# A change to a kernel

A Trainium2 kernel in raw Bass. Each change is traced through the code before it is run; then its result is given, and at the end why.

## The inputs

From the reference program:

~~~python
D_MODEL = 1024
BATCH = 1
SEQ = 1024
DEPTH = 1
DEC_BATCH = 8
DEC_SEQ = 4
PAST_LEN = 512
PAGE_SIZE = 128
MIX_WIDTH = D_MODEL
GDN_WIDTH = MIX_WIDTH // 2
GDN_HEADS = 4
GDN_DK = GDN_WIDTH // GDN_HEADS
GDN_DV = GDN_WIDTH // GDN_HEADS
GDN_CONV = 4
GDN_CHUNK = 64
DIFF_WIDTH = MIX_WIDTH - GDN_WIDTH
DIFF_HEADS = 4
DIFF_DV = DIFF_WIDTH // DIFF_HEADS
DIFF_DQK = DIFF_DV // 2
Q_BLOCK = 128
D_FF = 2816
FFN_CONV = 3
EPS = 1e-6
COL_GDN_Z = 3 * GDN_WIDTH
COL_GDN_B = 4 * GDN_WIDTH
COL_GDN_A = COL_GDN_B + GDN_HEADS
COL_DIFF = COL_GDN_A + GDN_HEADS
IN_COLS = COL_DIFF + 3 * DIFF_WIDTH
kernel_name = 'hybrid_gdn_diffattn_step'
~~~

The reference program's inputs, by name, type and shape:

~~~text
x_prompt: float32 [1, 1024, 1024]
x_sample: float32 [8, 4, 1024]
state_gdn_conv: float32 [1, 8, 3, 1536]
state_gdn_S: float32 [1, 8, 4, 128, 128]
cache_k: float32 [1, 40, 128, 4, 128]
cache_v: float32 [1, 40, 128, 4, 128]
page_table: int32 [8, 4]
state_ffn_conv: float32 [1, 8, 2, 5632]
attn_norm_g: float32 [1, 1024]
w_in: float32 [1, 1024, 3592]
gdn_conv_w: float32 [1, 4, 1536]
gdn_A_log: float32 [1, 4]
gdn_dt_bias: float32 [1, 4]
gdn_out_norm_g: float32 [1, 128]
diff_q_norm_g: float32 [1, 64]
diff_k_norm_g: float32 [1, 64]
diff_lambda_q1: float32 [1, 64]
diff_lambda_k1: float32 [1, 64]
diff_lambda_q2: float32 [1, 64]
diff_lambda_k2: float32 [1, 64]
diff_subln_g: float32 [1, 128]
w_out: float32 [1, 1024, 1024]
ffn_norm_g: float32 [1, 1024]
w_up: float32 [1, 1024, 5632]
ffn_conv_w: float32 [1, 3, 5632]
ffn_conv_b: float32 [1, 5632]
w_down: float32 [1, 2816, 1024]
~~~

## The kernel

This version passes the check below. Parts that the changes do not touch are left out, as marked.

~~~python
import math
from contextlib import ExitStack
import concourse.bass as bass
from concourse import mybir
F32 = mybir.dt.float32
F32R = mybir.dt.float32r
BF16 = mybir.dt.bfloat16
I32 = mybir.dt.int32
ALU = mybir.AluOpType
ACT = mybir.ActivationFunctionType
AX = mybir.AxisListType
P = 128
D = 1024
KT = D // P
SEQ = 1024
NB = 8
NL = 4
NS = NB * NL
T = SEQ + NS
NG = 3
TG = T // NG
H = 4
DH = 128
HALF = 64
# ... lines 25 to 31 left out
PAGE = 128
NPG = 4
PAST = NPG * PAGE
# ... lines 35 to 38 left out
NT = SEQ // P
CREDIT = 2
# ... lines 41 to 51 left out
def r32(ap):
    return ap.bitcast(F32)
# ... lines 54 to 57 left out
class Memory:
    def __init__(self, nc, base=16512, limit=229344):
        self.nc, self.top, self.limit, self.held = nc, base, limit, ExitStack()
    def take(self, size):
        at = (self.top + 31) // 32 * 32
        self.top = at + size
        assert self.top <= self.limit, (self.top, self.limit)
        return at
    def at(self, name, shape, dt, offset):
        return self.nc.alloc_sbuf_tensor_at(name, shape, dt, offset=offset)
    def sb(self, name, shape, dt=F32):
        return self.at(name, shape, dt, self.take(math.prod(shape[1:]) * (2 if dt == BF16 else 4)))
    def ps(self, name, shape, dt=F32):
        return self.held.enter_context(self.nc.psum_tensor(name, shape, dt))
    def free(self):
        self.held.close()
def hybrid_step(nc, i, o):
    held = []
    def sem(name):
        held.append(nc.alloc_semaphore(name=name))
        return held[-1]
# ... lines 79 to 83 left out
    x_scratch = nc.dram_tensor("x_scratch", (P, KT, T), F32, kind="Internal").ap()
# ... lines 85 to 87 left out
    keep = Memory(nc)
    c = {
        "ident": keep.sb("ident", [P, P]),
# ... lines 91 to 100 left out
    feat = keep.at("feat", [P, 5 * H, T], F32, feat_at)
    ba = keep.sb("ba", [P, NT + 1, 2 * H])
    x_split = Memory(nc, keep.top)
    x_hi = x_split.sb("x_hi", [P, KT, T], F32R)
    x_lo = x_split.sb("x_lo", [P, KT, T], F32R)
    c["free"] = x_split.top
    c["buf_at"] = (keep.limit - 4 * 4 * G_BUF) // 32 * 32
# ... lines 108 to 113 stand in the diff
    assert c["limit"] <= c["buf_at"]
    held.extend(z_out)
    phase(delta_and_attention, i, o, c, feat, ba, key_in, at_scratch, dd_scratch, z_out)
    phase(sample_stage, i, o, c, feat, ba, key_in, z_scratch)
    o_split = Memory(nc, keep.top)
# ... lines 119 to 125 stand in the diff
def project_group(nc, out, g, w_hi, w_lo, x_hi, x_lo):
    for k in range(KT):
        for i, (w, x) in enumerate(((w_hi, x_hi), (w_hi, x_lo), (w_lo, x_hi))):
# ... lines 129 to 131 left out
def norm_and_projection(nc, i, o, c, feat, ba, x_hi, x_lo, x_scratch, z_scratch, z_out, sem):
    m = Memory(nc, c["free"], c["buf_at"])
    raw = [m.sb(f"win_raw{s}", [P, KT, P]) for s in range(2)]
    w_hi = [m.sb(f"win_hi{s}", [P, KT, P], F32R) for s in range(2)]
    w_lo = [m.sb(f"win_lo{s}", [P, KT, P], F32R) for s in range(2)]
# ... lines 137 to 149 left out
    sq = [m.at(f"head_sq{s}", [P, TG], F32, scale_at + 4 * TG * s) for s in range(2)]
# ... lines 151 to 161 left out
    x_in = [flat[:, t * D:(t + 1) * D] for t in range(NT + 1)]
# ... lines 163 to 183 left out
    loaded = [sem(f"win_loaded{s}") for s in range(2)]
    split_hi, split_lo = sem("win_split_hi"), sem("win_split_lo")
    projected, evacuated = sem("win_projected"), sem("win_evacuated")
    state_put, tail_kept = sem("g_state_put"), sem("g_tail_kept")
    tap0, taps, tap_step = sem("g_tap0"), sem("g_taps"), sem("g_tap_step")
    pads = sem("g_pads")
    ba_loaded, ba_split, ba_projected, ba_kept, ba_turned, ba_put = (
        sem(f"ba_{x}") for x in ("loaded", "split", "projected", "kept", "turned", "put"))
# ... lines 192 to 237 left out
    def bank(kind, x):
# ... lines 239 to 260 left out
    with nc.Block() as block:
        @block.sync
        def _(sp):
# ... lines 264 to 273 left out
            def load(n, s, col):
                sp.wait_ge(split_lo, done(n - 2))
                sp.dma_start(raw[s][:, :, :], w[:, :, bass.ds(col, P)]).then_inc(loaded[s], 16)
# ... lines 277 to 305 left out
        def _(pool):
# ... lines 307 to 336 left out
            def square(j):
# ... lines 338 to 356 left out
                hi, lo = hi_lo(j)
# ... lines 358 to 363 left out
        def _(act):
# ... lines 365 to 399 left out
            def high(n, s):
                act.wait_ge(loaded[s], high_loaded(n, s))
                act.wait_ge(projected, done(n - 2))
                nc.scalar.activation(w_hi[s][:, :, :], raw[s][:, :, :], ACT.Copy).then_inc(split_hi, 1)
# ... lines 404 to 508 left out
        def _(dve):
# ... lines 510 to 512 left out
            def low(n, s):
                dve.wait_ge(split_hi, done(n))
                nc.vector.tensor_tensor(w_lo[s][:, :, :], raw[s][:, :, :], r32(w_hi[s][:, :, :]),
                                        ALU.subtract).then_inc(split_lo, 1)
# ... lines 517 to 523 left out
                nc.vector.tensor_scalar(diag[t % 2][0:n, 0:n], c["ident"][0:n, 0:n], rstd[0:n, t:t + 1], None, ALU.mult
                                        ).then_inc(diag_made, 1)
# ... lines 526 to 663 left out
        def _(pe):
# ... lines 665 to 692 left out
            nc.tensor.transpose(psum[0][:, 0, 0:20], rows[:, :], c["ident"][0:20, 0:20]).then_inc(rows_turned, 1)
# ... lines 694 to 757 left out
            def sum_squares(j):
# ... lines 759 to 763 left out
                summed = halves_r if e else ones_r
                hi, lo = hi_lo(j)
# ... lines 766 to 798 left out
def chunk_masks(nc, m, sem, n, name):
    up = m.sb(f"{name}_up", [n, n])
# ... lines 801 to 844 left out
def delta_and_attention(nc, i, o, c, feat, ba, key_in, at_scratch, dd_scratch, z_out, sem):
# ... lines 846 to 854 left out
    AT, PT, kbg, kdec, vb, qg = (pair_of(n, W4) for n in ("c_AT", "c_PT", "c_kbg", "c_kdec", "c_vb", "c_qg"))
    e_row = [m.sb(f"c_e_row{s}", W4) for s in range(3)]
    AT_off = m.sb("c_AT_off", W4)
    ET, u, wT, vn, S_dec = (m.sb(f"c_{n}", W4) for n in ("ET", "u", "wT", "vn", "S_dec"))
# ... lines 859 to 865 left out
    up, far, ranks_made, emit_ranks = chunk_masks(nc, m, sem, P, "c")
# ... lines 867 to 880 left out
    scored, maxed, expd, inverted, weighted, scaled, mapped = (
        sem(f"a_{n}") for n in ("scored", "maxed", "expd", "inverted", "weighted", "scaled", "mapped"))
# ... lines 883 to 893 left out
    D_kept, DT_kept, decayed, vn_ready, S_done = (sem(f"c_{n}") for n in ("D_kept", "DT_kept", "decayed", "vn_ready", "S_done"))
# ... lines 895 to 897 left out
    NC = NT
# ... lines 899 to 936 left out
    def cols(h, b, at=0):
# ... lines 938 to 956 left out
    with nc.Block() as block:
# ... lines 958 to 1083 left out
                    mm = nc.tensor.matmul(chain[0][:, h * P:(h + 1) * P], beta(n)[:, h:h + 1].to_broadcast([P, P]), c["ident"][:, :],
                                          start=True, stop=True)
# ... lines 1086 to 1103 left out
                    mm = nc.tensor.transpose(side[:, h * P:(h + 1) * P], feat[:, H + h, toks(n)], c["ident"][:, :])
# ... lines 1105 to 1112 left out
                    mm = nc.tensor.transpose(side[:, h * P:(h + 1) * P], feat[:, 2 * H + h, toks(n)], c["ident"][:, :])
# ... lines 1114 to 1225 left out
                    mm = nc.tensor.transpose(turned_ps[:, j, :], e[a % NE][0][:, b * P:(b + 1) * P], c["ident"][:, :])
# ... lines 1227 to 1290 left out
        def _(act):
# ... lines 1292 to 1335 left out
            def keep_o(n):
                act.wait_ge(o_done, n + 1)
                bank = side if n < NC - 1 else chain[0]
# ... lines 1339 to 1369 left out
        def _(dve):
# ... lines 1371 to 1432 left out
            def next_state(n):
                dve.wait_ge(S_product, n + 1)
                dve.wait_ge(decayed, n + 1)
                nc.vector.tensor_tensor(S[(n + 1) % 2][:, :, :], heads(side[:, :]), S_dec[:, :, :], ALU.add).then_inc(S_done, 1)
            def maxima(a):
                n = (units[a][1] + 1) * P
                dve.wait_ge(scored, 2 * a + 2)
# ... lines 1440 to 1488 left out
            new_values(NC - 1)
# ... lines 1490 to 1505 stand in the diff
    gb = m.sb("s_gb", [P, 2])
    eg, nbeg, dec, o_sq, o_root = (m.sb(f"s_{n}", [P, 1]) for n in ("eg", "nbeg", "dec", "o_sq", "o_root"))
# ... lines 1508 to 1514 stand in the diff
    NR = H * RW
    NK = 3
# ... lines 1517 to 1523 stand in the diff
    zero16 = m.sb("p_zero16", [P, P], BF16)
    e = [m.sb(f"p_e{t}", [P, PAST + NS]) for t in range(NBT)]
# ... lines 1526 to 1533 left out
    sign_row = m.sb("p_sign_row", [1, P])
# ... lines 1535 to 1551 stand in the diff
    bank_a, bank_b = m.ps("s_bank_a", [P, 512]), m.ps("s_bank_b", [P, 512])
    key_ps = [m.ps(f"p_key_ps{x}", [P, 512]) for x in range(2)]
# ... lines 1554 to 1556 left out
    masks_ready, rows_ready, zero_made, pe_done = (sem(f"s_{n}") for n in ("masks_ready", "rows_ready", "zero_made", "pe_done"))
    act_done, dve_done, q_rows_put, decayed = (sem(f"s_{n}") for n in ("act_done", "dve_done", "q_rows_put", "decayed"))
    PE = {n: k + 1 for k, n in enumerate("first kv_turned A AA DT w vn qS o S0 S1 S2 S3 S4 S5 S6 S7 o_turned".split())}
    SC = {n: k + 1 for k, n in enumerate("gb e_row eg ET w o_sq o o_root".split())}
    DV = {n: k + 1 for k, n in enumerate(
        "fold w_zero q_zero far own arg dec KE AT PT nbeg kbg kdec vb I_AT A I_AA DT vn spread0 spread1 "
# ... lines 1563 to 1565 left out
    made, setup_ps, setup_sb, q_put = sem("p_made"), sem("p_setup_ps"), sem("p_setup_sb"), sem("p_q_put")
    key_turned, key_kept = ([sem(f"p_{n}{x}") for x in range(2)] for n in ("key_turned", "key_kept"))
# ... lines 1568 to 1573 stand in the diff
        sem(f"o_{x}") for x in ("squared", "sq_summed", "totalled", "rooted", "inverted", "hi_done", "lo_done", "spread", "normed", "gated"))
    few_squared, few_summed, few_rooted, few_inverted, few_normed = (
        sem(f"o_few_{x}") for x in ("squared", "summed", "rooted", "inverted", "normed"))
    def mine(h):
        return slice(h * NS, (h + 1) * NS)
    AT_EROW, AT_GB, AT_ROW, AT_LATER, AT_KK, AT_KQ = 0, P, P + NS, P + 2 * NS, P + 3 * NS, P + 4 * NS
    def first_cols(at, n=NS):
# ... lines 1581 to 1600 left out
        h, half = head_and_half(x)
# ... lines 1602 to 1607 left out
    with nc.Block() as block:
        @block.sync
        def _(sp):
            sp.dma_start(state[:, :, :], i["state_gdn_S"][0].rearrange("b h k v -> k (b h) v")).then_inc(state_in, 16)
            for b in range(NK, NB):
# ... lines 1613 to 1615 left out
                if b == NK:
                    sp.dma_start(v_new[:, :], o["v_sample"].rearrange("a b l h d -> (a b l) (h d)")).then_inc(vn_in, 16)
                    sp.dma_start(z_few[:, :, :], z_scratch[:, :, SEQ:T]).then_inc(z_few_in, 16)
                    sp.dma_start(zT, z_scratch[:, :, 0:SEQ]).then_inc(z_in, 16)
            for b in range(NV, NB):
                for x in range(2):
                    sp.wait_ge(key_turned[x], 2 * b)
# ... lines 1623 to 1630 stand in the diff
                pool.memset(t[:, :], fill).then_inc(masks_ready, 1)
            pool.wait_ge(masks_ready, 3)
            for t, n, fill in ((up, NS, 0.0), (far_wide, P, NEG)):
# ... lines 1634 to 1648 left out
            nc.gpsimd.tensor_tensor(row_g[:, :, :], over(up[:, :], 1, R), over(g_gate, 2, R), ALU.mult).then_inc(rows_ready, 1)
            nc.gpsimd.tensor_tensor(row_b[:, :, :], over(c["ident"][0:NS, 0:NS], 1, R), over(b_gate, 2, R), ALU.mult
                                    ).then_inc(rows_ready, 1)
            pool.memset(zero16[:, :], 0.0).then_inc(zero_made, 1)
            pool.memset(strip[:, :], 0.0).then_inc(strip_zero, 1)
            pool.memset(o_eps[:, :], DH * EPS).then_inc(strip_zero, 1)
            pool.wait_ge(strip_zero, 2)
            pool.memset(strip[:, 1:2], 1.0).then_inc(strip_made, 1)
# ... lines 1657 to 1659 left out
            for t in range(NBT):
                for x in range(2):
                    lo = x * HALF
# ... lines 1663 to 1683 left out
            pool.wait_ge(act_done, SC["e_row"])
            pool.wait_ge(dve_done, DV["q_zero"])
            nc.gpsimd.tensor_tensor(own_tokens(q_rows[:, :, :]), q.rearrange("p h (b l) -> p h b l", b=NB),
                                    e_row[:, :, :].rearrange("p h (b l) -> p h b l", b=NB), ALU.mult).then_inc(q_rows_put, 1)
# ... lines 1688 to 1719 left out
                    nc.tensor.matmul(first_cols(AT_GB + 1, 1)[mine(h), :], c["ident"][0:NS, 0:NS], b_gate[:, h:h + 1], start=True, stop=True)
# ... lines 1721 to 1732 left out
                        mm = nc.tensor.matmul(bank_b[mine(h), x * DH:(x + 1) * DH], rows[:, h, :], c["ident"][:, :], start=True, stop=True)
# ... lines 1734 to 1737 left out
                    mm = nc.tensor.matmul(bank_a[mine(h), 0:NS], AT[mine(h), :], c["ident"][mine(h), mine(h)], start=True, stop=True)
# ... lines 1739 to 1786 left out
                nc.tensor.transpose(bank_b[:, 0:P], o_rows[:, :], c["ident"][:, :]).then_inc(pe_done, 1)
# ... lines 1788 to 1793 left out
                    nc.tensor.transpose(fresh_ps[1][:, t * NS:(t + 1) * NS], maskT[:, t, :], c["ident"][0:NS, 0:NS])
# ... lines 1795 to 1834 left out
                    nc.tensor.transpose(score[t][:, j * P:(j + 1) * P], e[t][:, j * PAGE:(j + 1) * PAGE], c["ident"][:, :])
                nc.tensor.transpose(fresh_ps[t][0:NS, 0:P], e[t][:, PAST:PAST + NS], c["ident"][:, :]).then_inc(map_turned, 1)
# ... lines 1837 to 1850 left out
                    mm = nc.tensor.transpose(fresh_ps[t][:, h * P:(h + 1) * P], out_rows[t][:, h * DH:(h + 1) * DH], c["ident"][:, :])
# ... lines 1852 to 1922 left out
        def _(act):
            nc.scalar.preload_act_table(ACT.Exp)
            def square(g, t):
# ... lines 1926 to 1928 left out
                nc.scalar.activation(sq[t % SET][:, 0:width(g)], head_out[t][:, GROUPS[g]], ACT.Square).then_inc(squared, 1)
            def keep_keys(b, first=False):
                for h in (0, 2):
                    act.wait_ge(key_turned[0], 2 * b + h // 2 + 1)
                    if b >= 2 and h == 0:
                        act.wait_ge(scored, b - 1)
                    nc.scalar.copy(keyT[b % 2][:, h, :], key_ps[0][:, :]).then_inc(key_kept[0], 1)
# ... lines 1936 to 1944 left out
            def keep_out(t):
                act.wait_ge(multiplied, t + 1)
                nc.scalar.copy(out_rows[t], score[t][:, :]).then_inc(out_kept, 1)
            def root(g):
                act.wait_ge(sq_summed, NH * (g + 1))
# ... lines 1950 to 1953 left out
            def high(g):
                act.wait_ge(inverted, g + 1)
                if g >= 2:
                    act.wait_ge(spread_done, NH * (g - 1))
                nc.scalar.copy(roots_hi[g % 2][:, 0:width(g)], roots[:, 0:width(g)]).then_inc(hi_done, 1)
            keep_keys(0, first=True)
            act.wait_ge(pe_done, PE["first"])
            nc.scalar.copy(gb[:, :], first_cols(AT_GB, 2)).then_inc(act_done, 1)
            nc.scalar.activation(e_row[:, :, :], first_cols(AT_EROW, P).rearrange("p (h t) -> p h t", h=H), ACT.Exp).then_inc(act_done, 1)
# ... lines 1963 to 1970 left out
            for b in range(NB):
# ... lines 1972 to 1976 left out
                if b == SB:
                    nc.scalar.preload_act_table(ACT.Exp)
                if b + 1 < NB:
                    keep_keys(b + 1)
                if b < 2:
                    for t in range(SET):
                        square(b + 1, t)
                    high(b)
# ... lines 1985 to 2002 stand in the diff
            keep_out(0)
            nc.scalar.preload_act_table(ACT.Sqrt)
            act.wait_ge(act_done, SC["o"])
            nc.scalar.activation(o_root[:, :], o_sq[:, :], ACT.Sqrt, bias=o_eps[:, :], scale=1.0).then_inc(act_done, 1)
# ... lines 2007 to 2009 left out
            def root_few(t):
                act.wait_ge(few_summed, t + 1)
# ... lines 2012 to 2017 stand in the diff
            root_few(1)
        @block.vector
        def _(dve):
            def keep_keys(b, spreads=None):
                for h in range(H):
                    if h % 2:
                        dve.wait_ge(key_turned[1], 2 * b + h // 2 + 1)
                        if b >= 2 and h == 1:
                            dve.wait_ge(scored, b - 1)
                        nc.vector.tensor_copy(keyT[b % 2][:, h, :], key_ps[1][:, :]).then_inc(key_kept[1], 1)
# ... lines 2028 to 2030 left out
                nc.vector.tensor_reduce(out=fold[:, :], in_=c["ident"][:, :].rearrange("p (h t) -> p t h", h=H), axis=AX.X, op=ALU.add
                                        ).then_inc(dve_done, 1)
# ... lines 2033 to 2040 left out
            def delta_first():
                dve.wait_ge(act_done, SC["e_row"])
                dve.wait_ge(dve_done, DV["far"])
                nc.vector.scalar_tensor_tensor(out=ET[:, :], in0=first_cols(AT_ROW), scalar=gb[:, 0:1], in1=far[:, :],
                                               op0=ALU.subtract, op1=ALU.add).then_inc(dve_done, 1)
# ... lines 2046 to 2054 left out
            def delta_by_token():
                dve.wait_ge(pe_done, PE["kv_turned"])
                dve.wait_ge(dve_done, DV["nbeg"])
                for out, x, scale in ((kbg, 0, nbeg[:, :]), (kdec, 0, dec[:, :]), (vb, 1, gb[:, 1:2])):
                    nc.vector.tensor_scalar(out[:, :], bank_b[:, x * DH:(x + 1) * DH], scale, None, ALU.mult).then_inc(dve_done, 1)
                nc.vector.tensor_tensor(I_AT[:, :], fold[:, :], AT[:, :], ALU.subtract).then_inc(dve_done, 1)
# ... lines 2061 to 2069 left out
            def delta_new():
                dve.wait_ge(pe_done, PE["vn"])
                nc.vector.tensor_copy(vn[:, :], bank_b[:, 0:DH]).then_inc(dve_done, 1)
# ... lines 2073 to 2134 left out
            def low(g):
                n = width(g)
                dve.wait_ge(hi_done, g + 1)
                nc.vector.tensor_tensor(roots_lo[g % 2][:, 0:n], roots[:, 0:n], r32(roots_hi[g % 2][:, 0:n]), ALU.subtract
                                        ).then_inc(lo_done, 1)
# ... lines 2140 to 2151 left out
                nc.vector.tensor_copy(spread_r[:, x * SET:(x + 1) * SET, :], over(c["ident"][:, x:P:NS], 2, [P, SET, P])
                                      ).then_inc(spread_made, 1)
# ... lines 2154 to 2195 left out
            keep_map(1)
            add_rows(0)
# ... lines 2198 to 2203 stand in the diff
def output_and_mlp(nc, i, o, c, feat, o_hi, o_lo, o_at, feat_at, x_scratch, sem):
# ... lines 2205 to 2213 stand in the diff
    rstd = m.sb("h_rstd", [P, T])
    rows = m.sb("f_rows", [NRW, Q * P])
    x_hi = m.at("h_hi", [P, KT, T], F32R, feat_at + 4 * 3 * H * T)
    low_at = [feat_at + 4 * k * T for k in range(4)] + [m.take(4 * T) for k in range(4)]
    x_lo = [m.at(f"h_lo{k}", [P, T], F32R, low_at[k]) for k in range(KT)]
    square = [m.at(f"h_square{k}", [P, T], F32, low_at[k]) for k in range(KT)]
# ... lines 2220 to 2230 left out
    y_few = m.at("y_few", [NS, D], F32, feat_at)
    up = [m.ps(f"f_up{b}", [P, 512]) for b in range(4)]
    down = [m.ps(f"f_down{b}", [P, 512]) for b in range(4)]
    w_o = i["w_out"][0].rearrange("(k p) n -> p k n", p=P)
    w_u = i["w_up"][0].rearrange("(k p) n -> p k n", p=P)
    w_d = i["w_down"][0]
    loaded = [sem(f"w_loaded{s}") for s in range(2)]
    split_hi, split_lo = sem("w_split_hi"), sem("w_split_lo")
    unit_done, unit_kept = sem("unit_done"), sem("unit_kept")
    x_in, o_hi_done, o_lo_done = sem("x_in"), sem("w_o_hi_done"), sem("w_o_lo_done")
    squared, gathered, h_hi_done, h_lo_done = (sem(f"hn_{x}") for x in ("squared", "gathered", "hi_done", "lo_done"))
    totalled, rooted, inverted = (sem(f"hn_{x}") for x in ("totalled", "rooted", "inverted"))
    rows_in, rows_turned, rows_kept = sem("f_rows_in"), sem("f_rows_turned"), sem("f_rows_kept")
    pads, state_put, tail_kept = sem("f_pads"), sem("f_state_put"), sem("f_tail_kept")
    tap0, tap1, taps, activated = (sem(f"f_{x}") for x in ("tap0", "tap1", "taps", "activated"))
# ... lines 2246 to 2251 stand in the diff
    FIRST = NO * NG
    ND = KT * NG
    TURNS = FT // 2
# ... lines 2255 to 2264 stand in the diff
            def load(n, s, src):
                if not isinstance(n, int) or n >= 2:
                    sp.wait_ge(split_lo, done(n - 2))
                sp.dma_start(raw[s][:, :, :], src).then_inc(loaded[s], 16)
            def load_up(m_, s, p):
                load(NO + m_, s, w_u[:, :, bass.ds(p * P + s * FF, P)])
# ... lines 2271 to 2276 left out
                sp.dma_start(rows[NB * F_PAD + CF:NRW, :], i["ffn_conv_b"][:, a:b]).then_inc(rows_in, 16)
            def load_down(it):
# ... lines 2279 to 2285 stand in the diff
                if n % 2:
                    load_rows(n // 2)
            for k in range(2):
                load_up(k, k, 0)
# ... lines 2290 to 2299 left out
                    load_up(4 * it + k, k % 2, 2 * it + 1)
# ... lines 2301 to 2315 stand in the diff
            pool.sem_inc(tail_kept, CREDIT)
# ... lines 2317 to 2320 left out
            with pool.Fori(0, FT) as it:
                for s in range(2):
                    n, j = 2 * it + s, it + s * FT
                    pool.wait_ge(taps, done(n - 2))
# ... lines 2325 to 2327 left out
                for s in range(2):
                    n, j = 2 * it + s, it + s * FT
                    pool.wait_ge(unit_kept, RING + 1 + unit_of(n, 2))
                    nc.gpsimd.tensor_copy(tail[:, bass.ds(j, 1), 0:F_PAD], pre[s][:, SEQ:SEQ + F_PAD].unsqueeze(1))
                    nc.gpsimd.tensor_copy(tail[:, bass.ds(j, 1), F_PAD:F_TAIL].rearrange("p o (b r) -> p (o b) r", r=F_PAD),
# ... lines 2333 to 2353 stand in the diff
                nc.scalar.activation(x_hi[:, n, :], hT[:, n, :], ACT.Copy, scale=c["cols"][:, KT + n:KT + n + 1]).then_inc(h_hi_done, 1)
                if n < NO - 1:
                    high(n + 2, n % 2)
            act.wait_ge(totalled, 1)
            for g in range(NG):
                nc.scalar.activation(rstd[:, g * TG:(g + 1) * TG], down[g][:, 0:TG], ACT.Sqrt, bias=c["eps"][:, :], scale=1.0
# ... lines 2360 to 2363 left out
            def first_tap(it, k):
                m_, s, p = 4 * it + k, k % 2, 2 * it + k // 2
                j = p + s * FT
                act.wait_ge(unit_kept, RING + 1 + unit_of(m_, 2))
# ... lines 2368 to 2374 left out
            def activate(it, k):
                act.wait_ge(taps, done(4 * it + k))
                nc.scalar.activation(acc[0][:, 0:F_OUT], acc[0][:, 0:F_OUT], ACT.Silu).then_inc(activated, 1)
            def gate_high(p, x):
                act.wait_ge(gated, p + 1)
                nc.scalar.copy(g_hi[:, x, :], prod[:, :]).then_inc(gate_hi, 1)
            def turn(it, first=False, last=False):
# ... lines 2382 to 2394 left out
                if not first:
                    act.wait_ge(partial, ND * it)
                nc.scalar.copy(d_hi[:, :, :], raw_d[:, :, :]).then_inc(d_split_hi, 1)
# ... lines 2398 to 2403 left out
            first_tap(LAST, 3)
            for q in range(NTG):
                if q == 5:
                    gate_high(2 * LAST + 1, 1)
                act.wait_ge(tail_turned, q + 1)
                nc.scalar.copy(tail_tok[:, q * 4 * P:(q + 1) * 4 * P], up[2 + q % 2][0:F_TAIL, :]).then_inc(tail_rows, 1)
# ... lines 2410 to 2426 stand in the diff
                dve.wait_ge(split_hi, done(n))
                nc.vector.tensor_tensor(w_lo[s][:, :, :], raw[s][:, :, :], r32(w_hi[s][:, :, :]), ALU.subtract).then_inc(split_lo, 1)
            def residual(n, g):
                u = NG * n + g
                dve.wait_ge(unit_done, u + 1)
                if g == 0:
                    dve.wait_ge(x_in, 16 * (n + 1))
                h = hT[:, n, g * TG:(g + 1) * TG]
                nc.vector.tensor_tensor(h, up[u % RING][:, 0:TG], h, ALU.add).then_inc(unit_kept, 1)
            def gather(n):
                dve.wait_ge(squared, n + 1)
# ... lines 2438 to 2442 left out
            def h_low(n):
                dve.wait_ge(h_hi_done, n + 1)
                dve.wait_ge(gathered, n + 1)
                nc.vector.scalar_tensor_tensor(out=x_lo[n][:, :], in0=hT[:, n, :], scalar=c["cols"][:, KT + n:KT + n + 1],
                                               in1=r32(x_hi[:, n, :]), op0=ALU.mult, op1=ALU.subtract).then_inc(h_lo_done, 1)
            def keep_rows(q):
# ... lines 2449 to 2461 stand in the diff
                for g in range(NG):
# ... lines 2463 to 2465 left out
                if n < NO - 1:
                    low(n + 2, n % 2)
# ... lines 2468 to 2476 left out
            def evacuate(it, u):
# ... lines 2478 to 2480 left out
                if g == 0:
                    dve.wait_ge(taps, done(m_ - 2))
# ... lines 2483 to 2489 left out
                else:
                    nc.vector.tensor_tensor(pre[s][:, F_PAD + g * TG:F_SAMPLE], ps[:, 0:TG - NS], rstd[:, g * TG:SEQ], ALU.mult)
                    nc.vector.tensor_tensor(samples(pre[s], F_SAMPLE, F_PAD, F_PAD, NL),
                                            ps[:, TG - NS:TG].rearrange("p (b l) -> p b l", b=NB),
                                            rstd[:, SEQ:T].rearrange("p (b l) -> p b l", b=NB), ALU.mult).then_inc(unit_kept, 1)
            def later_taps(it, k):
                m_, s, p = 4 * it + k, k % 2, 2 * it + k // 2
                j = p + s * FT
                for t in (1, 2):
                    dve.wait_ge(tap0 if t == 1 else tap1, (m_ + 1) if t == 1 else done(m_))
                    nc.vector.scalar_tensor_tensor(
                        out=acc[s][:, 0:F_OUT], in0=pre[s][:, t:t + F_OUT],
                        scalar=col[:, bass.ds(j, 1), NB * F_PAD + t:NB * F_PAD + t + 1].rearrange("p o r -> p (o r)"),
                        in1=acc[s][:, 0:F_OUT], op0=ALU.mult, op1=ALU.add).then_inc(tap1 if t == 1 else taps, 1)
            def gate(p):
                dve.wait_ge(activated, p + 1)
                dve.wait_ge(taps, done(2 * p + 1))
# ... lines 2507 to 2511 left out
            def gate_low(p, x):
                dve.wait_ge(gate_hi, p + 1)
                nc.vector.tensor_tensor(g_lo[:, x, :], prod[:, :], r32(g_hi[:, x, :]), ALU.subtract).then_inc(gate_lo, 1)
            def add(it, d, bank):
                dve.wait_ge(partial, ND * it + (d + 1))
                h = hT[:, d // NG, (d % NG) * TG:(d % NG + 1) * TG]
                nc.vector.tensor_tensor(h, bank[:, 0:TG], h, ALU.add).then_inc(summed, 1)
            def turn(it, first=False, last=False):
# ... lines 2520 to 2556 left out
                nc.vector.tensor_tensor(d_lo[:, :, :], raw_d[:, :, :], r32(d_hi[:, :, :]), ALU.subtract).then_inc(d_split_lo, 1)
# ... lines 2558 to 2560 left out
            with dve.Fori(1, LAST) as it:
                turn(it)
            turn(LAST, last=True)
            later_taps(LAST, 3)
            gate(2 * LAST + 1)
# ... lines 2566 to 2571 stand in the diff
                pe.wait_ge(rows_in, 48 * (q + 1))
                for j in range(Q):
                    mm = nc.tensor.transpose(down[q][:, j * NRW:(j + 1) * NRW], rows[:, j * P:(j + 1) * P], c["ident"][0:NRW, 0:NRW])
                mm.then_inc(rows_turned, 1)
# ... lines 2576 to 2583 stand in the diff
                    if k == KT - 1:
                        mm.then_inc(unit_done, 1)
            for n in range(1, NO):
                s = n % 2
                pe.wait_ge(split_lo, done(n))
                for g in range(NG):
                    u = NG * n + g
                    pe.wait_ge(unit_kept, u + 1)
                    project_group(nc, up[u % RING][:, 0:TG], g, w_hi[s], w_lo[s], o_hi, o_lo).then_inc(unit_done, 1)
                if 1 <= n < 5:
                    turn_rows(n - 1)
            pe.wait_ge(split_lo, done(NO))
# ... lines 2596 to 2602 stand in the diff
                    mm.then_inc(totalled, 1)
                pe.wait_ge(h_lo_done, k + 1)
                for g in range(NG):
                    at = slice(g * TG, (g + 1) * TG)
                    for x, (a, b) in enumerate(((w_hi, x_hi[:, k, at]), (w_hi, x_lo[k][:, at]), (w_lo, x_hi[:, k, at]))):
                        mm = nc.tensor.matmul(up[g][:, 0:TG], a[0][:, k, :], b, start=(k + x == 0), stop=(k == KT - 1 and x == 2))
                    if k == KT - 1:
                        mm.then_inc(unit_done, 1)
            def up_unit(it, u):
                k, g = u // NG, u % NG
                m_, s = 4 * it + k, k % 2
                if g == 0:
                    pe.wait_ge(split_lo, done(NO + m_))
# ... lines 2616 to 2628 left out
            def down_unit(it, d):
                pe.wait_ge(summed, ND * it + (d + 1))
                down_part(down[d % RING], d, (0, 1), True, True).then_inc(partial, 1)
# ... lines 2632 to 2648 left out
                    mm = nc.tensor.transpose(up[2 + q % 2][0:F_TAIL, j * P:(j + 1) * P], tail[:, 4 * q + j, :], c["ident"][:, :])
                mm.then_inc(tail_turned, 1)
            def turn_y(t):
                pe.wait_ge(summed, RING + ND * LAST + NG * t + NG)
                for half in range(2):
                    if t >= 1:
                        pe.wait_ge(y_kept, 2 * t + half - 1)
# ... lines 2656 to 2658 left out
                        mm = nc.tensor.transpose(up[2 + half][:, (n % 4) * P:(n % 4 + 1) * P], hT[:, t, n * P:(n + 1) * P], c["ident"][:, :])
                    mm.then_inc(y_turned, 1)
            pe.wait_ge(unit_kept, RING + FIRST + 12 * TURNS - 1)
            pe.wait_ge(summed, RING + ND * LAST)
# ... lines 2663 to 2667 left out
            pe.wait_ge(unit_kept, RING + FIRST + 12 * TURNS)
# ... lines 2669 to 2671 left out
            for d in range(ND):
                if d < 6:
                    down_part(FINAL[d], d, (1,), False, True).then_inc(partial, 1)
                else:
                    pe.wait_ge(summed, RING + ND * LAST + d - 5)
# ... lines 2677 to 2688 stand in the diff
        'w_up', 'ffn_conv_w', 'ffn_conv_b', 'w_down']
_OUTS = [('y_prompt', (1, SEQ, D)), ('y_sample', (NB, NL, D)), ('gdn_conv_prompt', (1, 1, G_PAD, 3 * GW)),
         ('gdn_S_prompt', (1, 1, H, DH, DH)), ('k_prompt', (1, 1, SEQ, H, DH)), ('v_prompt', (1, 1, SEQ, H, DH)),
         ('ffn_conv_prompt', (1, 1, F_PAD, 2 * FF)), ('gdn_conv_sample', (1, NB, G_PAD, 3 * GW)),
         ('gdn_S_sample', (1, NB, H, DH, DH)), ('k_sample', (1, NB, NL, H, DH)), ('v_sample', (1, NB, NL, H, DH)),
# ... lines 2694 to 2710 left out
~~~

## The check

Each version is built for the chip and then run in the instruction-level simulator with its race detector on. The run must end, and the outputs must be finite and agree with the reference within bounds. A version can fail by a data race, a semaphore race, a deadlock, NaN or inf, wrong values, a read of memory that it has not written, or a refusal by the build. The simulator fills memory that was never written with NaN and refuses most reads of bytes that still belong to an earlier tile. The race detector takes semaphore waits and drains, with what follows from them, as order. Queue order serves between TensorE's matmuls and transposes, except in the row-tile case below; on another engine it does not order a compute instruction's write after an earlier compute instruction's read, whatever the distance. It also counts as data races, when nothing orders them, two engines on one PSUM bank and 32-partition quadrant, reads included; two matmuls from different row tiles of one tiling mode into one bank and quadrant; and two Pool instructions in which different Q7 cores both read or both write the same 16 partitions, the cores being counted from each operand's start partition. A wait on an engine's compute instruction covers its earlier compute instructions. Most reads of SBUF or PSUM bytes last written under another tensor's name are refused, padding included.

## Change 1, to the kernel above

~~~diff
--- before.py
+++ after.py
@@ -108,6 +108,12 @@
     z_out = [nc.alloc_semaphore(name=f"z_out{s}") for s in range(2)]
     phase(norm_and_projection, i, o, c, feat, ba, x_hi, x_lo, x_scratch, z_scratch, z_out)
     c["free"] = keep.top
+    w_out = Memory(nc, keep.top + 4 * 2 * KT * T)
+    w_out_at = w_out.take(6 * 4 * KT * P)
+    c["w_raw"] = [keep.at(f"w_raw{s}", [P, KT, P], F32, w_out_at + 4 * KT * P * s) for s in range(2)]
+    c["w_hi"], c["w_lo"] = ([keep.at(f"w_{x}{s}", [P, KT, P], F32R, w_out_at + 4 * KT * P * (2 + 2 * s + (x == "lo"))) for s in range(2)]
+                            for x in ("hi", "lo"))
+    c["w_out_at"], c["w_out_end"] = w_out_at, w_out.top
     NK = 3
     c["limit"] = keep.limit - NK * 4 * NPG * GW
     key_in = [keep.at(f"p_key{s}", [P, NPG, GW], F32, c["limit"] + s * 4 * NPG * GW) for s in range(NK)]
@@ -119,7 +125,7 @@
     o_at = o_split.take(4 * 2 * KT * T)
     o_hi = o_split.at("o_hi", [P, KT, T], F32R, o_at)
     o_lo = o_split.at("o_lo", [P, KT, T], F32R, o_at + 4 * KT * T)
-    c["free"] = o_split.top
+    c["free"] = c["w_out_end"]
     phase(output_and_mlp, i, o, c, feat, o_hi, o_lo, o_at, feat_at, x_scratch)
 def ln_rows(ap):
     return ap.rearrange("a (k p) -> (a k) p", p=P)
@@ -1490,16 +1496,20 @@
             next_state(NC - 1)
     m.free()
 def sample_stage(nc, i, o, c, feat, ba, key_in, z_scratch, sem):
-    m = Memory(nc, c["free"], c["limit"])
+    m = Memory(nc, c["free"], c["w_out_at"])
+    late = Memory(nc, c["w_out_at"] + 4 * 4 * KT * P, c["limit"])
+    over_raw = Memory(nc, c["w_out_at"], c["w_out_at"] + 2 * 4 * KT * P)
+    over_split = Memory(nc, over_raw.limit, late.top)
     R = [NS, H, NS]
     WP = NS + NL
     row_g, row_b = (m.sb(f"s_{n}", R) for n in ("row_g", "row_b"))
     ET, A, AT, PT, I_AT, I_AA, fold, far = (
         m.sb(f"s_{n}", [P, NS]) for n in ("ET", "A", "AT", "PT", "I_AT", "I_AA", "fold", "far"))
     DT = m.sb("s_DT", [P, P])
-    kbg, kdec, vb, vn, o_rows = (m.sb(f"s_{n}", [P, DH]) for n in ("kbg", "kdec", "vb", "vn", "o_rows"))
-    e_row = m.sb("s_e_row", [P, H, NS])
-    w_at = m.take(4 * H * NB * WP)
+    kbg, kdec, vb, vn = (over_raw.sb(f"s_{n}", [P, DH]) for n in ("kbg", "kdec", "vb", "vn"))
+    o_rows = m.sb("s_o_rows", [P, DH])
+    e_row = over_raw.sb("s_e_row", [P, H, NS])
+    w_at = over_raw.take(4 * H * NB * WP)
     w_pad = m.at("s_w_pad", [P, H, NB * WP], F32, w_at)
     q_rows = m.sb("s_q_rows", [P, H, NB * WP])
     spread = m.at("s_spread", [P, 2, NB // 2, DH], F32, w_at)
@@ -1508,7 +1518,7 @@
     state = m.sb("s_state", [P, NB * H, DH])
     own = m.sb("s_own", [P, NB])
     up, later = (m.sb(f"s_{n}", [NS, NS]) for n in ("up", "later"))
-    far_wide = m.sb("s_far_wide", [P, P])
+    far_wide = over_raw.sb("s_far_wide", [P, P])
     NBT = 2
     SB = NB // NBT
     RW = 2 * NL
@@ -1517,7 +1527,7 @@
     NV = NB - 2
     val_wide = [m.sb(f"p_val{b}", [P, NPG, GW]) for b in range(4, NV)]
     v_new = m.sb("p_v_new", [NS, GW])
-    keyT = [m.sb(f"p_keyT{s}", [P, H, PAST]) for s in range(2)]
+    keyT = [over_split.sb("p_keyT0", [P, H, PAST]), m.sb("p_keyT1", [P, H, PAST])]
     QS = NR + RW
     q_pad = [m.sb(f"p_q{t}", [P, H * SB * QS]) for t in range(NBT)]
     q_few = [m.sb(f"p_q_few{t}", [P, H * SB * RW]) for t in range(NBT)]
@@ -1535,17 +1545,17 @@
     sign = m.sb("p_sign", [P, 1])
     NH = 2 * H
     SET = 4
-    sq = [m.sb(f"o_sq{x}", [P, TG]) for x in range(2)] + [e[x][:, 0:TG] for x in range(2)]
+    sq = [late.sb(f"o_sq{x}", [P, TG]) for x in range(2)] + [e[x][:, 0:TG] for x in range(2)]
     sq_few = [sq[t][:, 0:H * SB * NL].rearrange("p (h n) -> p h n", h=H) for t in range(NBT)]
     o_junk = sq[0][:, 0:DH]
     roots_few = [m.sb(f"o_roots_few{t}", [P, H, SB * NL]) for t in range(NBT)]
-    strip = m.sb("o_strip", [P, NS + 1])
-    spread_r = m.sb("o_spread_r", [P, NH, P], F32R)
+    strip = late.sb("o_strip", [P, NS + 1])
+    spread_r = late.sb("o_spread_r", [P, NH, P], F32R)
     o_eps = m.sb("o_eps", [P, 1])
-    z_few = m.sb("o_z_few", [P, H, NS])
-    roots = m.sb("o_roots", [P, TG])
-    roots_hi = [m.sb(f"o_roots_hi{x}", [P, TG], F32R) for x in range(2)]
-    roots_lo = [m.sb(f"o_roots_lo{x}", [P, TG], F32R) for x in range(2)]
+    z_few = late.sb("o_z_few", [P, H, NS])
+    roots = late.sb("o_roots", [P, TG])
+    roots_hi = [late.sb(f"o_roots_hi{x}", [P, TG], F32R) for x in range(2)]
+    roots_lo = [late.sb(f"o_roots_lo{x}", [P, TG], F32R) for x in range(2)]
     head_out = [feat[:, t if t < H else 2 * H + t, :] for t in range(NH)]
     zT = feat[:, 4 * H:5 * H, 0:SEQ]
     GROUPS = [slice(0, TG), slice(TG, 2 * TG), slice(2 * TG, SEQ), slice(SEQ, T)]
@@ -1568,6 +1578,7 @@
     scored, fresh_scored, masked, max_parts, maxed, expd, summed, inverse, weight, weighted, map_turned, map_kept, multiplied, out_kept, out_turned, out_added = (
         sem("p_" + n) for n in ("scored fresh_scored masked max_parts maxed expd summed inverse weight weighted map_turned "
                                 "map_kept multiplied out_kept out_turned out_added").split())
+    w_in, w_high = [sem(f"o_w_in{n}") for n in range(2)], sem("o_w_high")
     z_in, z_few_in, z_made, strip_zero, strip_made, spread_made = (
         sem(f"o_{x}") for x in ("z_in", "z_few_in", "z_made", "strip_zero", "strip_made", "spread_made"))
     squared, sq_summed, totalled, rooted, inverted, hi_done, lo_done, spread_done, normed, gated = (
@@ -1623,8 +1634,12 @@
                 for j in range(NPG):
                     sp.dma_start(key_in[(b - 1) % NK][j:PAGE:NPG, :, :], load_page(sp, i, c, "cache_v", b, j)).then_inc(v_in[b], 16)
             sp.wait_ge(dve_done, DV["S7"])
+            sp.wait_ge(decayed, H)
+            for n in range(2):
+                sp.dma_start(c["w_raw"][n][:, :, :], i["w_out"][0].rearrange("(k p) n -> p k n", p=P)[:, :, n * P:(n + 1) * P]).then_inc(w_in[n], 16)
             sp.dma_start(o["gdn_S_sample"][0].rearrange("b h k v -> k (b h) v"), state[:, :, :]).then_inc(state_out, 16)
             sp.wait_ge(state_out, 16)
+            sp.wait_ge(w_in[1], 16)
         @block.gpsimd
         def _(pool):
             for t, fill in ((up, 1.0), (far_wide, 0.0), (later, 1.0)):
@@ -1985,18 +2000,17 @@
                     for t in range(SET, NH):
                         square(b + 1, t)
                     root(b + 1)
-                if b == 2:
-                    act.wait_ge(z_in, 16)
-                    for t in range(H):
-                        nc.scalar.activation(zT[:, t, :], zT[:, t, :], ACT.Silu).then_inc(z_made, 1)
-                    act.wait_ge(z_few_in, 16)
-                    nc.scalar.activation(z_few[:, :, :], z_few[:, :, :], ACT.Silu).then_inc(z_made, 1)
                 if b == 3:
                     high(2)
                     act.wait_ge(pe_done, PE["o"])
                     act.wait_ge(sq_summed, NH * NG)
                     nc.scalar.activation(o_junk, bank_a[:, 0:DH], ACT.Square, accum_out=o_sq[:, :]).then_inc(act_done, 1)
                     nc.scalar.copy(o_rows[:, :], bank_a[:, 0:DH]).then_inc(act_done, 1)
+                    act.wait_ge(z_in, 16)
+                    for t in range(H):
+                        nc.scalar.activation(zT[:, t, :], zT[:, t, :], ACT.Silu).then_inc(z_made, 1)
+                    act.wait_ge(z_few_in, 16)
+                    nc.scalar.activation(z_few[:, :, :], z_few[:, :, :], ACT.Silu).then_inc(z_made, 1)
                 if b == SB:
                     exps(0)
             exps(1)
@@ -2012,6 +2026,9 @@
                 nc.scalar.activation(roots_few[t][:, :, :], key_ps[t][:, 0:H * SB * NL].rearrange("p (h n) -> p h n", h=H), ACT.Sqrt,
                                      bias=o_eps[:, :], scale=1.0).then_inc(few_rooted, 1)
             square_few(0)
+            act.wait_ge(w_in[0], 16)
+            act.wait_ge(scored, NB)
+            nc.scalar.copy(c["w_hi"][0][:, :, :], c["w_raw"][0][:, :, :]).then_inc(w_high, 1)
             keep_out(1)
             root_few(0)
             square_few(1)
@@ -2198,6 +2215,8 @@
             delta_norm()
             delta_gate()
             norm_few(0)
+            dve.wait_ge(w_high, 1)
+            nc.vector.tensor_tensor(c["w_lo"][0][:, :, :], c["w_raw"][0][:, :, :], r32(c["w_hi"][0][:, :, :]), ALU.subtract)
             add_rows(1)
             norm_few(1)
     m.free()
@@ -2205,9 +2224,7 @@
     m = Memory(nc, c["free"])
     hT = feat[:, H:3 * H, :]
     head_out = [feat[:, t if t < H else 2 * H + t, :] for t in range(2 * H)]
-    raw = [m.sb(f"w_raw{s}", [P, KT, P]) for s in range(2)]
-    w_hi = [m.sb(f"w_hi{s}", [P, KT, P], F32R) for s in range(2)]
-    w_lo = [m.sb(f"w_lo{s}", [P, KT, P], F32R) for s in range(2)]
+    raw, w_hi, w_lo = c["w_raw"], c["w_hi"], c["w_lo"]
     NRW = NB * F_PAD + CF + 1
     Q = 11
     col = m.sb("f_col", [P, 2 * FT, NRW])
@@ -2246,6 +2263,7 @@
     gated, gate_hi, gate_lo = (sem(f"f_{x}") for x in ("gated", "gate_hi", "gate_lo"))
     d_loaded, d_split_hi, d_split_lo, partial, summed = (sem(f"dn_{x}") for x in ("loaded", "split_hi", "split_lo", "partial", "summed"))
     tail_turned, tail_rows, tail_out = sem("f_tail_turned"), sem("f_tail_rows"), sem("f_tail_out")
+    few_turned, few_kept, last_kept = sem("y_few_turned"), sem("y_few_kept"), sem("y_last_kept")
     y_turned, y_kept, y_out = sem("y_turned"), sem("y_kept"), [sem(f"y_out{s}") for s in range(2)]
     RING = 4
     NO = KT
@@ -2255,10 +2273,11 @@
     LAST = TURNS - 1
     NTG = 2 * FT // 4
     FINAL = up[0:2] + down
+    FEW = FINAL[0:3]
     def unit_of(m_, g):
         return FIRST + 3 * m_ + g
     def w_loads(n):
-        return 8 * n + 16
+        return 8 * n
     with nc.Block() as block:
         @block.sync
         def _(sp):
@@ -2279,7 +2298,8 @@
                 sp.dma_start(raw_d[:, :, :], w_d[bass.ds(it * (2 * P), 2 * P), :].rearrange("(x p) d -> p x d", x=2)
                              ).then_inc(d_loaded, 16)
             for n in range(NO):
-                load(n, n % 2, w_o[:, :, n * P:(n + 1) * P])
+                if n >= 2:
+                    load(n, n % 2, w_o[:, :, n * P:(n + 1) * P])
                 if n < 2:
                     for t in ((0,), range(1, KT))[n]:
                         sp.dma_start(hT[:, t, :], x_scratch[:, t, :]).then_inc(x_in, 16)
@@ -2301,15 +2321,20 @@
             sp.wait_ge(tail_rows, NTG)
             sp.dma_start(o["ffn_conv_prompt"].rearrange("a b r w -> (a b r) w"), tail_tok[0:F_PAD, :]).then_inc(tail_out, 16)
             sp.dma_start(o["ffn_conv_sample"].rearrange("a b r w -> (a b r) w"), tail_tok[F_PAD:F_TAIL, :]).then_inc(tail_out, 16)
-            for t in range(KT):
+            y_rows = o["y_prompt"].rearrange("a (n p) d -> p (a n) d", p=P)
+            for t in range(KT - 1):
                 sp.wait_ge(y_kept, 2 * t + 2)
-                sp.dma_start(o["y_prompt"].rearrange("a (n p) d -> p (a n) d", p=P)[:, :, t * P:(t + 1) * P], y[t % 2][:, :, :]
-                             ).then_inc(y_out[t % 2], 16)
-            sp.wait_ge(y_kept, 2 * KT + 2)
+                sp.dma_start(y_rows[:, :, t * P:(t + 1) * P], y[t % 2][:, :, :]).then_inc(y_out[t % 2], 16)
+            t = KT - 1
+            sp.wait_ge(y_kept, 2 * t + 1)
+            sp.dma_start(y_rows[:, 0:NT // 2, t * P:(t + 1) * P], y[t % 2][:, 0:NT // 2, :]).then_inc(y_out[t % 2], 16)
+            sp.wait_ge(last_kept, 1)
+            sp.dma_start(y_rows[:, NT // 2:NT, t * P:(t + 1) * P], y[t % 2][:, NT // 2:NT, :]).then_inc(y_out[t % 2], 16)
+            sp.wait_ge(few_kept, 3)
             sp.dma_start(o["y_sample"].rearrange("b l d -> (b l) d"), y_few[:, :]).then_inc(tail_out, 16)
             sp.wait_ge(tail_out, 48)
-            for s in range(2):
-                sp.wait_ge(y_out[s], 16 * KT // 2)
+            sp.wait_ge(y_out[0], 16 * KT // 2)
+            sp.wait_ge(y_out[1], 16 * KT // 2 + 16)
         @block.gpsimd
         def _(pool):
             pool.sem_inc(state_put, CREDIT)
@@ -2333,21 +2358,21 @@
                                           samples(pre[s], F_SAMPLE, F_PAD, NL, F_PAD)).then_inc(tail_kept, 1)
         @block.scalar
         def _(act):
-            act.sem_inc(split_hi, CREDIT)
-            nc.scalar.preload_act_table(ACT.Sqrt)
+            act.sem_inc(split_hi, CREDIT + 1)
             def high(n, s):
-                act.wait_ge(loaded[s], w_loads(n - s))
+                if not isinstance(n, int) or n >= 2:
+                    act.wait_ge(loaded[s], w_loads(n - s))
                 if not isinstance(n, int) or n >= 2:
                     act.wait_ge(unit_done, 3 * n - 3)
                 nc.scalar.copy(w_hi[s][:, :, :], raw[s][:, :, :]).then_inc(split_hi, 1)
-            def o_high(t):
-                nc.scalar.copy(o_hi[:, t, :], head_out[t]).then_inc(o_hi_done, 1)
-            for t in range(3):
-                o_high(t)
-            high(0, 0)
-            for t in range(3, KT):
+            def o_high(t, at=slice(0, T)):
+                nc.scalar.copy(o_hi[:, t, at], head_out[t][:, at]).then_inc(o_hi_done, 1)
+            for g in range(NG):
+                o_high(0, slice(g * TG, (g + 1) * TG))
+            for t in range(1, KT):
                 o_high(t)
             high(1, 1)
+            nc.scalar.preload_act_table(ACT.Sqrt)
             for n in range(NO):
                 act.wait_ge(unit_kept, RING + 3 * n + 3)
                 nc.scalar.activation(square[n][:, :], hT[:, n, :], ACT.Square).then_inc(squared, 1)
@@ -2410,17 +2435,20 @@
             for t in range(KT):
                 if t >= 2:
                     act.wait_ge(y_out[t % 2], 16 * (t // 2))
-                for half in range(2):
+                if t == KT - 1:
+                    act.wait_ge(few_turned, 1)
+                    nc.scalar.copy(y_few[:, 0:512], FEW[0][0:NS, :]).then_inc(few_kept, 1)
+                for half in range(2 if t < KT - 1 else 1):
                     act.wait_ge(y_turned, 2 * t + half + 1)
                     nc.scalar.copy(y[t % 2][:, 4 * half:4 * half + 4, :], up[2 + half][:, :].rearrange("p (n d) -> p n d", d=P)
                                    ).then_inc(y_kept, 1)
-            for half in range(2):
-                act.wait_ge(y_turned, 2 * KT + half + 1)
-                nc.scalar.copy(y_few[:, half * 512:(half + 1) * 512], up[2 + half][0:NS, :]).then_inc(y_kept, 1)
+            act.wait_ge(few_turned, 3)
+            nc.scalar.copy(y_few[:, 512 + 3 * P:512 + 4 * P], FEW[2][0:NS, 0:P]).then_inc(few_kept, 1)
         @block.vector
         def _(dve):
-            for x in (split_lo, taps, tap1):
+            for x in (taps, tap1):
                 dve.sem_inc(x, CREDIT)
+            dve.sem_inc(split_lo, CREDIT + 1)
             dve.sem_inc(unit_kept, RING)
             dve.sem_inc(summed, RING)
             def low(n, s):
@@ -2449,13 +2477,12 @@
                 dve.wait_ge(rows_turned, q + 1)
                 nc.vector.tensor_copy(col[:, q * Q:(q + 1) * Q, :].rearrange("p j r -> p (j r)"),
                                       down[q][:, 0:Q * NRW]).then_inc(rows_kept, 1)
-            def o_low(t):
-                dve.wait_ge(o_hi_done, t + 1)
-                nc.vector.tensor_tensor(o_lo[:, t, :], head_out[t], r32(o_hi[:, t, :]), ALU.subtract).then_inc(o_lo_done, 1)
-            for t in range(3):
-                o_low(t)
-            low(0, 0)
-            for t in range(3, KT):
+            def o_low(t, g=NG - 1, at=slice(0, T)):
+                dve.wait_ge(o_hi_done, t + g + 1)
+                nc.vector.tensor_tensor(o_lo[:, t, at], head_out[t][:, at], r32(o_hi[:, t, at]), ALU.subtract).then_inc(o_lo_done, 1)
+            for g in range(NG):
+                o_low(0, g, slice(g * TG, (g + 1) * TG))
+            for t in range(1, KT):
                 o_low(t)
             low(1, 1)
             for n in range(NO):
@@ -2566,6 +2593,11 @@
             gate_low(2 * LAST + 1, 1)
             for d in range(ND):
                 add(LAST, d, FINAL[d % 6])
+            dve.wait_ge(few_turned, 2)
+            nc.vector.tensor_copy(y_few[:, 512:512 + 3 * P], FEW[1][0:NS, 0:3 * P]).then_inc(few_kept, 1)
+            dve.wait_ge(y_out[1], 16 * ((KT - 1) // 2))
+            dve.wait_ge(y_turned, 2 * KT)
+            nc.vector.tensor_copy(y[1][:, NT // 2:NT, :], up[3][:, :].rearrange("p (n d) -> p n d", d=P)).then_inc(last_kept, 1)
         @block.tensor
         def _(pe):
             def turn_rows(q):
@@ -2576,8 +2608,9 @@
             pe.wait_ge(split_lo, done(0))
             pe.wait_ge(unit_kept, NG)
             for k in range(KT):
-                pe.wait_ge(o_lo_done, k + 1)
                 for g in range(NG):
+                    if k == 0 or g == 0:
+                        pe.wait_ge(o_lo_done, g + 1 if k == 0 else NG + k)
                     at = slice(g * TG, (g + 1) * TG)
                     for x, (a, b) in enumerate(((w_hi, o_hi), (w_hi, o_lo), (w_lo, o_hi))):
                         mm = nc.tensor.matmul(up[g][:, 0:TG], a[0][:, k, :], b[:, k, at], start=(k + x == 0), stop=(k == KT - 1 and x == 2))
@@ -2596,7 +2629,7 @@
             pe.wait_ge(unit_kept, FIRST + NG)
             pe.wait_ge(rows_kept, 4)
             for k in range(KT):
-                if k == KT - 2:
+                if k == KT // 2:
                     pe.wait_ge(gathered, KT)
                     for g in range(NG):
                         mm = nc.tensor.matmul(down[g][:, 0:TG], c["ones"][:, :], rstd[:, g * TG:(g + 1) * TG], start=True, stop=True)
@@ -2677,12 +2710,15 @@
                     down_part(FINAL[d % 6], d, (0, 1), True, True).then_inc(partial, 1)
                 if d % NG == NG - 1 and d >= 2 * NG - 1:
                     turn_y(d // NG - 1)
+            def turn_few(bank, tiles):
+                for x, t in enumerate(tiles):
+                    mm = nc.tensor.transpose(bank[0:NS, x * P:(x + 1) * P], hT[:, t, SEQ:T], c["ident"][:, :])
+                mm.then_inc(few_turned, 1)
+            pe.wait_ge(summed, RING + ND * LAST + ND - 3)
+            turn_few(FEW[0], range(0, 4))
+            turn_few(FEW[1], range(4, KT - 1))
             turn_y(KT - 1)
-            for half in range(2):
-                pe.wait_ge(y_kept, 2 * KT + half - 1)
-                for t in range(4 * half, 4 * half + 4):
-                    mm = nc.tensor.transpose(up[2 + half][0:NS, (t % 4) * P:(t % 4 + 1) * P], hT[:, t, SEQ:T], c["ident"][:, :])
-                mm.then_inc(y_turned, 1)
+            turn_few(FEW[2], (KT - 1,))
 _INS = ['x_prompt', 'x_sample', 'state_gdn_conv', 'state_gdn_S', 'cache_k', 'cache_v', 'page_table', 'state_ffn_conv',
         'attn_norm_g', 'w_in', 'gdn_conv_w', 'gdn_A_log', 'gdn_dt_bias', 'gdn_out_norm_g', 'diff_q_norm_g', 'diff_k_norm_g',
         'diff_lambda_q1', 'diff_lambda_k1', 'diff_lambda_q2', 'diff_lambda_k2', 'diff_subln_g', 'w_out', 'ffn_norm_g',
~~~

### Trace

1. Hunks in order.
- Top level: six `w_out` buffers of 4*8*128 = 4096 B are named early, at `keep.top + 4*2*KT*T`. `c["free"]` for the last phase becomes `c["w_out_end"]`.
- `sample_stage` memory: `m` ends at `w_out_at`. `over_raw` lies on raw0/raw1, `over_split` on hi0/lo0, and `late` starts at hi1. `kbg kdec vb vn e_row w_pad spread far_wide`, `keyT0`, `sq`, `strip`, `spread_r`, `z_few` and the `roots` tiles move.
- New `w_in`, `w_high`: SP loads two weight tiles, ACT makes hi0, DVE makes lo0.
- ACT: the Silu block on z moves from b==2 to the end of b==3.
- Output phase: loads 0 and 1 go, `w_loads` drops 16, and `split_hi`/`split_lo` start at `CREDIT + 1`. `o_hi`/`o_lo` tile 0 is cut in three, and the Sqrt preload moves later.
- The `ones` sum moves to k=4.
- Tail: `few_turned`, `few_kept`, `last_kept`; banks `FEW`; the last y tile is split over ACT and DVE.

2. Do the offsets agree? 4*2*8*1056 = 67584 is a multiple of 32, so `w_out_at` equals the old `o_split.top` after rounding. The order raw0, raw1, hi0, lo0, hi1, lo1 ends at +24576, the size of the six removed `m.sb` tiles. The last phase's other tensors keep their places, and no name is allocated twice.

3. Space. `over_raw`: 4*512 + 512 + 4*4*8*36 (4608) + 512 = 7680 of 8192. `over_split`: keyT0 is 4*512*4 = 8192 of 8192. `late`: 2816 + 160 + 4096 + 512 + 1408 + 2816 + 2816 = 14624, so `keep.top` may reach 204768 - 83968 - 14624 = 106176. Known `keep` contents (base 16512, ident 512, feat 84480, ba 288) come to 101792, leaving 4384 for lines left out. The printed part of `m`: 7680 to `q_rows`, 192 for gb and the [P,1] tiles, state 16384, own and masks 288, val_wide 16384, v_new 2048, keyT1 8192, q_pad 5120, q_few 1024, e 4352, zero16 256, sign tiles 544, roots_few 512, o_eps 32 = 63008 of 67584. That leaves 4576 for omitted lines 1526 to 1533. Neither total can be closed; nothing printed exceeds its limit.

4. Do the raw loads overwrite live data? SP waits `dve_done` S7 and `decayed` H. `kbg`, `vb` and `w_pad` feed steps before S0; `kdec` and `spread` feed PE S0 to S7, which DVE's S adds consume. `far_wide` goes into `far` early on DVE. `e_row` is read by Pool for `q_rows` before PE qS, and by the state decay, which the added `decayed` wait names. A semaphore wait on an engine's compute instruction covers the earlier compute work of that engine. The lines incrementing `decayed` are omitted; its use as one count per head fits H.

5. keyT0 becomes hi0/lo0. Batches 0, 2, 4 and 6 use slot 0. `act.wait_ge(scored, b - 1)` shows that `scored` reaches b'+1 after batch b'; batch 6 needs 7. ACT waits `scored, NB` = 8 before writing hi0, and DVE writes lo0 only after `w_high`, which follows that wait. Raw0 is landed by `w_in[0]` on ACT and transitively on DVE. Printed uses of keyT end there. Whether `out_rows` or a map view aliases keyT0 is set in omitted lines.

6. Deadlock around `w_high`? SP needs S7, before DVE's final section by the printed order of delta work. ACT does `square_few(0)`, hi0, `keep_out(1)`, `root_few(0)`. DVE reaches its wait after `norm_few(0)`, which needs the root issued after hi0, so hi0 never needs DVE's later wait. No cycle.

7. Moved Silu. `z_made` now follows ACT's waits for PE "o" and `sq_summed` 24. A DVE gate placed before `delta_new` would close a cycle. The DVE batch loop is omitted, so the question stays open. Table: the next trip, b==SB=4, preloads Exp before `exps(0)`, so the activation table is right.

8. Phase crossing. lo0 carries no increment. DVE's later `norm_few(1)` writes head outputs that the next phase reads without printed waits, so the phase boundary already orders DVE work. SP waits `w_in[1]` explicitly for raw1.

9. Weight counts. With CREDIT=2, done(0)=3 on the existing scheme. `split_hi` and `split_lo` start at 3, standing for tile 0. high(1) and low(1) give 4 = done(1). load(2) waits 3, and raw0 was consumed last phase. `w_loads(2-0)` = 16: the first load on slot 0. n=3: 8*2=16. n=8: 64, after loads 2, 4, 6, 8. n=9 on slot 1: 64, loads 3, 5, 7, 9. All agree.

10. Tile 0 in thirds. `o_hi_done`: 1, 2, 3, then t+3, ending at 10. `o_low(t)` waits t+2+1 = t+3; its thirds wait g+1. PE waits 1, 2, 3 at k=0, then 3+k: 4 at k=1, 10 at k=7. The last head's read by ACT is ordered before x_hi overwrites it through `o_hi_done`, DVE and `unit_kept`.

11. The sum at k=4. PE waits `gathered, KT`; DVE's gathers need squares and residuals whose `unit_done` PE has already posted, and no gather needs PE at k≥4. `rows_kept, 4` has freed down[0..2]. No cycle.

12. Tail banks. FEW = up[0], up[1], down[0], i.e. FINAL 0, 1, 2, last used by d=18, 19, 20. The wait `ND - 3` = 21 adds covers d=0..20, hence both bank release and hT tiles 0..6. Tile 7 is turned after `turn_y(KT-1)`, which waits all 24. ACT reads FEW[0] and FEW[2], DVE FEW[1]: no two engines on one bank. Columns 0:512, 512:896, 896:1024 tile y_few; its bytes under x_lo0 were last read by PE before `few_turned`.

13. y tile 7. `y_kept` ends at 15 = 2*7+1. PE waits 13 and 14, met by t=6. ACT reads up[2], DVE up[3] after `y_turned` 16. DVE's wait `y_out[1]` 48: could the 7a transfer help meet it? That DMA needs `y_kept` 15, which ACT posts after its own wait for 48, so all three earlier transfers have landed. DVE writes rows 4:8, and 7a reads 0:4. 7b follows `last_kept`. The final wait of 80 is five transfers of 16, as the Trainium skill's DMA page requires full counts of 16. `few_kept` 3 and `tail_out` 48 are exact totals.

14. Weighing. No printed line yields a fault. Residual risks, in order: the moved Silu against an unseen DVE gate, the unseen space remainder, an unseen alias of keyT0. The riskiest new access is the hi0 write over keyT0, closed by `act.wait_ge(scored, NB)`; the raw loads are closed by `sp.wait_ge(dve_done, DV["S7"])` together with `sp.wait_ge(decayed, H)`. The forecast is a pass.

Verdict before the run: it passes the check (chance of passing: 83 in 100).

### Result

The version failed with a semaphore race.

~~~text
SemaphoreRace: DVE (I-10461) waits for semaphore $106 x_in >= 16, which can be met by SP (I-9841) (incremented it to 16) and also by SP (I-9848) (incremented it to 128): on hardware the wait may pass after either.
~~~

## Trying a fix

The message is about DVE's wait for x_in >= 16, which is `dve.wait_ge(x_in, 16 * (n + 1))` in `residual` at n=0. SP issues eight hT transfers with 16 each: I-9841 is tile 0, count 16, and I-9848 is tile 7, count 128. No wait stands between them, and one queue does not order their completions, so tile 7's increment can meet a wait meant for tile 0. The new `if n >= 2:` removed `load(1, ...)` from between tiles 0 and 1, and `high(1, 1)` no longer waits for it; likely that completion had ordered tile 0 before the residual. The waits at 32 to 112 have the same form. A repair has to leave no uncounted increment: waiting for the total, 16 * KT, does this at every tile and keeps the early weight loads.

~~~diff
--- before.py
+++ after.py
@@ -2459,5 +2459,5 @@
                 dve.wait_ge(unit_done, u + 1)
                 if g == 0:
-                    dve.wait_ge(x_in, 16 * (n + 1))
+                    dve.wait_ge(x_in, 16 * KT)
                 h = hT[:, n, g * TG:(g + 1) * TG]
                 nc.vector.tensor_tensor(h, up[u % RING][:, 0:TG], h, ALU.add).then_inc(unit_kept, 1)
~~~

The total of x_in is 8 * 16 = 128, so a wait for 128 needs every transfer and no later increment exists to race. SP issues all eight before its first wait for `split_lo` in this loop, so no cycle arises, and no space or semaphore is added. Left-out waits on x_in keep their counts. What remains is a second fault hidden behind this one, in the moved Silu, the keyT0 overlay or the new tail. Chance of passing: 80 in 100.

The patched version passed the check.

The pass confirms that waiting for all eight loads removes the reported race; the patched version was not run on a chip. The patch cures the fault but adds more order than needed: tile 0's residual now also waits for tiles 1 to 7, giving up that overlap. The waits at 32 to 112 share the form, but printed `low(2, 0)` already puts `load(2)`, issued after all eight, before them. "A repair has to leave no uncounted increment" is too strict: an uncounted increment is safe when it is ordered after the wait or after the counted increments, and a semaphore of its own for tile 0 would also serve.

## Why change 1 failed

Unless earlier waits of the waiting engine already cover the counted increments, a DMA increment that a wait on a semaphore raised by DMAs did not count is safe only if ordered after the wait or after the counted increments. In the new version nothing orders the increments of tiles 1 to 7 in either way. Before the change DVE ran `low(1, 1)` before any residual, and so waited on `load(1)`, issued after tile 0. That wait had covered tile 0, so an early increment could not let the residual start before tile 0 landed. That the detector accepted the old order for this reason is inferred from its passing.

A chip is exposed too: the Trainium skill's DMA page says two DMAs in flight on one semaphore can fill a count early, with stale reads observed on trn2. `unit_done` only delays the reader.

The trace in hindsight. Step 9 examined the deleted loads but only recounted `loaded`, `split_hi` and `split_lo`, closing with "All agree". It treated `load(1)` as a transfer of weights and never asked what else its wait ordered.

No step visited `x_in`, although the load hunk's context prints its eight increments. Listing what DVE has waited for before `residual(0, 0)` would have shown that, once the `loaded` wait was guarded, no printed wait left a load of this phase behind it.

Step 13 cited the DMA page's full-count rule for `y_out`, but it was not applied to this shared semaphore. Step 14's "No printed line yields a fault" is therefore false.

To carry over. When a change removes a DMA and the wait on its completion, check which earlier DMAs from that issuer the wait also covered, above all several loads counted on one semaphore whose partial count a consumer awaits.
